# A change to a kernel

A Trainium2 kernel in raw Bass. Each change is traced through the code before it is run; then its result is given, and at the end why.

## The inputs

From the reference program:

~~~python
D_MODEL = 1024
BATCH = 1
SEQ = 1024
DEPTH = 1
HEAD_DIM = 64
N_HEADS_NSA = 8
N_KV_NSA = 2
GROUP = N_HEADS_NSA // N_KV_NSA
N_HEADS_FOX = 8
D_NSA = N_HEADS_NSA * HEAD_DIM
D_KV_NSA = N_KV_NSA * HEAD_DIM
D_FOX = N_HEADS_FOX * HEAD_DIM
CMP_BLOCK = 32
CMP_STRIDE = 16
CMP_RATIO = CMP_BLOCK // CMP_STRIDE
CMP_HIDDEN = 128
SLC_BLOCK = 64
TOP_N = 16
WINDOW = 512
NSA_Q_BLOCK = 64
Q_BLOCK = 128
ROPE_THETA = 500000.0
ROPE_DIM = HEAD_DIM // 4
D_FF = 2816
N_MOD = 9
RMS_EPS = 1e-6
NEG_INF = -1e30
FORCE_SCORE = 1e4
IN_SIZES = (D_NSA, D_KV_NSA, D_KV_NSA, D_KV_NSA, D_KV_NSA, D_KV_NSA, D_KV_NSA,
            3 * N_HEADS_NSA, D_FOX, D_FOX, D_FOX, N_HEADS_FOX, D_MODEL, D_MODEL)
D_IN = sum(IN_SIZES)
kernel_name = "macaron_nsa_fox_hybrid_adaln"
_drawn_inputs = setup_inputs
def setup_inputs(seed: int = 0) -> dict:
    key = jax.random.key(seed)
    ks = jax.random.split(key, 32)
    L, D = DEPTH, D_MODEL
    def w(k, shape, fan_in, mult=1.0):
        return jax.random.normal(k, shape, jnp.float32) * (mult * fan_in ** -0.5)
    def gain(k, shape):
        return 1.0 + 0.05 * jax.random.normal(k, shape, jnp.float32)
    return {
        'x': jax.random.normal(ks[0], (BATCH, SEQ, D), jnp.float32),
        'c': jax.random.normal(ks[1], (BATCH, D), jnp.float32),
        'positions': (jnp.arange(SEQ, dtype=jnp.int32)[None, :]
                      + jax.random.randint(ks[2], (BATCH, 1), 0, 1024, dtype=jnp.int32)),
        'w_ada': w(ks[3], (L, D, N_MOD * D), D, 0.5),
        'b_ada': 0.02 * jax.random.normal(ks[4], (L, N_MOD * D), jnp.float32),
        'g_ffn1': gain(ks[5], (L, D)),
        'w_gate1': w(ks[6], (L, D, D_FF), D),
        'w_up1': w(ks[7], (L, D, D_FF), D),
        'w_down1': w(ks[8], (L, D_FF, D), D_FF),
        'g_mix': gain(ks[9], (L, D)),
        'w_in': w(ks[10], (L, D, D_IN), D),
        'b_forget': 3.0 + 0.5 * jax.random.normal(ks[11], (L, N_HEADS_FOX), jnp.float32),
        'pe_ck': 0.5 * jax.random.normal(ks[12], (L, CMP_BLOCK, HEAD_DIM), jnp.float32),
        'w1_ck': w(ks[13], (L, CMP_BLOCK * HEAD_DIM, CMP_HIDDEN), CMP_BLOCK * HEAD_DIM),
        'w2_ck': w(ks[14], (L, CMP_HIDDEN, HEAD_DIM), CMP_HIDDEN),
        'pe_cv': 0.5 * jax.random.normal(ks[15], (L, CMP_BLOCK, HEAD_DIM), jnp.float32),
        'w1_cv': w(ks[16], (L, CMP_BLOCK * HEAD_DIM, CMP_HIDDEN), CMP_BLOCK * HEAD_DIM),
        'w2_cv': w(ks[17], (L, CMP_HIDDEN, HEAD_DIM), CMP_HIDDEN),
        'w_up_nsa': w(ks[18], (L, D_NSA, D), D_NSA),
        'w_up_fox': w(ks[19], (L, D_FOX, D), D_FOX),
        'w_o': w(ks[20], (L, D, D), D),
        'g_ffn2': gain(ks[21], (L, D)),
        'w_gate2': w(ks[22], (L, D, D_FF), D),
        'w_up2': w(ks[23], (L, D, D_FF), D),
        'w_down2': w(ks[24], (L, D_FF, D), D_FF),
        'g_final': gain(ks[25], (D,)),
    }
def setup_inputs(seed=0):
    import zlib
    import numpy as np
    out = dict(_drawn_inputs(seed))
    spreads = {}
    factors = {'b_ada': 3.886,
     'g_ffn1': 6.812,
     'g_mix': 8.0,
     'b_forget': 3.86,
     'pe_ck': 8.0,
     'w1_ck': 5.323,
     'w2_ck': 5.494,
     'g_ffn2': 7.317,
     'pe_cv': 6.234}
    for name, (base, spread) in spreads.items():
        noise = np.random.default_rng([zlib.crc32(name.encode()), seed]).standard_normal(out[name].shape)
        drawn = base * np.exp(spread * noise) if base else spread * noise
        out[name] = __import__('jax').numpy.asarray(drawn.astype(out[name].dtype))
    for name, factor in factors.items():
        out[name] = (out[name] * factor).astype(out[name].dtype)
    return out
~~~

## The kernel

This version passes the check below. Parts that the changes do not touch are left out, as marked.

~~~python
from contextlib import ExitStack
import concourse.bass as bass
from concourse import mybir
F32 = mybir.dt.float32
F32R = mybir.dt.float32r
BF16 = mybir.dt.bfloat16
I32 = mybir.dt.int32
ALU = mybir.AluOpType
ACT = mybir.ActivationFunctionType
AX = mybir.AxisListType
P = 128
D = 1024
T = 1024
NT = D // P
HALF = 512
# ... lines 16 to 67 left out
        before = [o for o in owner[at:at + n] if o is not None]
# ... lines 69 to 112 left out
PAIRS = NF // 2
# ... lines 114 to 132 left out
D_PRODUCTS = (1, 7, 6, 5, 3, 4, 2)
D_BANKS = {**{j: (6, 7, 0, 1) for j in (1, 6, 5, 3, 2)}, **{j: (2, 3, 5, 4) for j in (7, 4)}}
D_GROUPS = [(j, k, min(2, PAIRS - k)) for j in D_PRODUCTS for k in range(0, PAIRS, 2)]
D_PER = len(D_GROUPS) // len(D_PRODUCTS)
D_N = len(D_GROUPS)
D_UNITS = ([(g, k, m) for g, (_, k0, n) in enumerate(D_GROUPS[:-2]) for k in range(k0, k0 + n) for m in range(4)]
           + [(g, k, m) for m in range(4) for g in (D_N - 2, D_N - 1) for k in range(D_GROUPS[g][1], sum(D_GROUPS[g][1:]))])
DOWN_AT = {(D_GROUPS[g][0], k, m): at + 1 for at, (g, k, m) in enumerate(D_UNITS)}
DOWN_DONE = [max(at + 1 for at, e in enumerate(D_UNITS) if e[0] == g) for g in range(D_N)]
D_LOADED = (6, 3, 4, 2)
D_IN = [16 * sum(1 + (D_GROUPS[i][0] in D_LOADED) for i in range(g % 3, g + 1, 3)) for g in range(D_N)]
# ... lines 144 to 146 left out
D_SUM_AT = [sum(D_SUM_OPS.get(j, 0) for j, _, _ in D_GROUPS[:g + 1]) for g in range(D_N)]
# ... lines 148 to 177 left out
GATES_T, KC_T, VC_T = range(3)
# ... lines 179 to 183 left out
M_RING = 5
# ... lines 185 to 239 left out
def build(nc, aps, outs):
    ctx = ExitStack()
    with ctx:
# ... lines 243 to 291 left out
        down_w = [(rt(a), rt(a + 1)) for a in (18, 22, 8)]
        down_a = [(rt(a), rt(a + 1)) for a in (20, 24, 10)]
        down_a_raw = [ft(8), ft(9), ft(10)]
# ... lines 295 to 303 left out
        def down_source(g):
            j, k, n = D_GROUPS[g]
# ... lines 306 to 428 left out
        def ffn_sems():
            one = {n: sem(f"f_{n}") for n in ("wh", "wl", "mm", "ws", "half", "seed", "p7", "u3", "c22", "sil", "act",
                                                 "dh", "dl", "ah", "al", "dn", "x", "xin", "ts")}
# ... lines 432 to 434 left out
        fsem = [both, both]
        once = {"wh": N_PROD, "wl": N_PROD, "mm": N_PROD, "ws": 8 * (PAIRS - 1) + D_SUM_AT[-1], "half": 4, "seed": 2 * (PAIRS - 1), "p7": 2 * (PAIRS - 1),
                "u3": 2 * (PAIRS - 1), "c22": 2 * (PAIRS - 1),
                "sil": 4 * PAIRS, "act": 4 * PAIRS, "ts": 4 * PAIRS, "dh": D_N, "dl": D_N, "ah": D_N, "al": D_N, "dn": len(D_UNITS), "x": X_DONE,
                "xin": 16 * NT, "row0": 16, "raw": 16 * PAIRS}
        st_once = [64 * PAIRS] + [16 * PAIRS] * 3
        dg_once = [D_IN[D_N - 3 + k] for k in range(3)]
# ... lines 442 to 445 left out
        fbase = [{**{n: f * (c + mix_counts.get(n, 0)) for n, c in once.items()}, "dg": [f * c for c in dg_once],
# ... lines 447 to 493 left out
        def o_out(og):
            e = upper_heads(og)
            if og < 2 * NT:
                return o_st[e][:, 0:HALF], o_st[e][:, HALF:T]
            h, half = divmod(og - 2 * NT, 2)
            return [t[4 + h // 2][e * HD:(e + 1) * HD, halves(half)] for t in (o_hi, o_lo)]
        def col(s, k=1):
            return slice(s % A_COLS, s % A_COLS + k)
        POOL_SUMS, DVE_SUMS = (1, 2, 3, 5), (6, 7)
        def square_used(e, k, j):
            h, n = divmod(j, NT)
            if k == 2:
                j = O_SUM_OF.get(j, j)
                sums, name = (O_SUM_P, "sp") if j in O_SUM_P else (O_SUM_D, "sd")
                e.wait_ge(nsem[name], (SUM_P if j in O_SUM_P else SUM_D)[k] + sums.index(j) + 1)
            elif n in (4, 6, 7):
                e.wait_ge(nsem["sd"], SUM_D[k] + 2 * h + (2 if n == 7 else 1))
            else:
                e.wait_ge(nsem["sp"], SUM_P[k] + 4 * h + (0, 0, 1, 2, 0, 3)[n] + 1)
        a_of = {1: (0, 0), 2: (0, 1), 4: (1, 1), 5: (1, 0), 6: (0, 0), 3: (0, 1)}
        def source_of(g):
            p, b, q = PRODUCTS[g]
            if p == 0:
                return quad_a[b][q // 10 - 1, q % 10 - 1]
            return s3[:] if q == 7 else quad_a[b][a_of[q]]
        def mix_source(g):
            u, i = divmod(g, 7)
            q = UNIT[i]
            return s3[:] if q == 7 else quad_a[u % 2][a_of[q]]
        def p7_of(u):
            return sg_t[1] if M_UNITS[u][0] == "M" else p7_mix[u % 2]
        def piece_source(u, j):
            return (bank_a[u % 2], p7_of(u), bank_e[u % 2], bank_b[u % 2])[j]
        def factor(u, j):
            kind, m = M_UNITS[u]
            return SCALE if (kind == "R" and m > 0) or (kind == "F" and M_PIECES[j][0] == 0) else 1.0
        def chunk(q, i):
            n, h = {1: (i, 0), 2: (4 + i, 0), 8: (i, 1), 7: (i, 1), 6: (i, 1), 5: (i, 0), 4: (4 + i, 0), 3: (4 + i, 1)}[q]
            return x[:, n, halves(h)]
        def x_count(q, i):
            return 4 * X_ORDER.index(q) + i + 1
        def p7_of_pair(p, b):
            return p7_up if b == UP else x[:, 4, halves(1)] if p == 1 else p7_gate
        def pair_loaded(e, f, p, b, row=1):
            s, z = fsem[f], fbase[f]
            if p == 0:
                e.wait_ge(s["row0"][b], z["row0"] + 16)
            if p > 0 or row == 1:
                e.wait_ge(s["raw"][b], z["raw"] + 16 * (p + 1))
        block = ctx.enter_context(nc.Block())
        w_pair = [(aps["wg1"], aps["wu1"]), (aps["wg2"], aps["wu2"])]
        w_even, w_odd = [aps["we1"], aps["we2"]], [aps["wo1"], aps["wo2"]]
        @block.sync
        def _(sp):
            sp.dma_start(c_raw[:], aps["c"]).then_inc(s_small, 16)
            sp.dma_start(b_ada[:], aps["b_ada"]).then_inc(s_small, 16)
            sp.dma_start(gains[:], aps["gains"]).then_inc(s_small, 16)
            for tile, name in ((rope_k, "rope_k"), (pe2, "pe2"), (b_fg, "b_fg"), (w2_f, "w2")):
                sp.dma_start(tile[:], aps[name]).then_inc(s_small, 16)
            def pair_load(f, p, b):
                sp.dma_start(pair_raw[b], w_pair[f][b][2 * p:2 * p + 2].rearrange("r p c -> p r c")).then_inc(fsem[f]["raw"][b], 16)
            def pair_row(f, b, row):
                sp.dma_start(pair_raw[b][:, row], w_pair[f][b][row]).then_inc(fsem[f][("row0", "raw")[row]][b], 16)
            def ada(j, m):
                sp.dma_start(ada_raw[m % 4], aps["w_ada"][m * P:(m + 1) * P, j * D:(j + 1) * D]).then_inc(s_ada[m % 4], 16)
            def act_store(f, p, q):
                s, z = fsem[f], fbase[f]
                sp.wait_ge(s["act"], z["act"] + 4 * p + ACT_ORDER[p].index(q) + 1)
                sp.dma_start(act_d[{1: 0, 3: 1, 2: 2}[q], p], act_q[q]).then_inc(s["st"][q], 16)
            def sum_stores(f, p):
                s, z = fsem[f], fbase[f]
                for i, j in enumerate(D_SUM):
                    sp.wait_ge(s["ts"], z["ts"] + 4 * p + i + 1)
                    sp.dma_start(act_d[j - 1, p], act_t[j]).then_inc(s["st"][0], 16)
            def down_even(f, i):
                k, n = 2 * i, min(2, PAIRS - 2 * i)
                sp.dma_start(down_e(k, n), w_even[f][k:k + n].rearrange("k p c -> p k c")).then_inc(s_ada[2 + i], 16)
            def down_load(f, g):
                s, z = fsem[f], fbase[f]
                j, k, n = D_GROUPS[g]
                if g >= 3:
                    sp.wait_ge(s["al"], z["al"] + g - 2)
                if j in D_LOADED:
                    sp.dma_start(split2(down_w_raw[g % 3], n), w_odd[f][0 if j in (3, 2) else 1, k:k + n].rearrange("k p c -> p k c")
                                 ).then_inc(s["dg"][g % 3], 16)
                if j in D_QUAD:
                    sp.wait_ge(s["st"][D_QUAD[j]], z["st"][D_QUAD[j]] + 16 * (k + n))
                else:
                    sp.wait_ge(s["st"][0], z["st"][0] + 64 * (k + n))
                sp.dma_start(split2(down_a_raw[g % 3], n), act_d[j - 1, k:k + n].rearrange("k p t -> p k t")).then_inc(s["dg"][g % 3], 16)
            def gate_up_loads(f, k):
                s, z = fsem[f], fbase[f]
                last = PAIRS - 1
                for p in range(PAIRS):
                    sp.wait_ge(s["wl"], z["wl"] + LAST_OF[p][GATE] + 1)
                    if p < last:
                        pair_load(f, p + 1, GATE)
                    else:
                        down_load(f, 0)
                        down_load(f, 1)
                    if f == 0 and 2 <= p <= 8:
                        for m in range(4, 8):
                            sp.wait_ge(s_ada_used, ADA0 + 8 * (p - 2) + m - 3)
                            ada(p, m)
                    if p > 0:
                        sum_stores(f, p - 1)
                    if p == last:
                        sp.wait_ge(s["mm"], z["mm"] + AT[last, UP, 1] + 1)
                        down_even(f, 0)
                    sp.wait_ge(s["wl"], z["wl"] + LAST_OF[p][UP] + 1)
                    if p < last:
                        pair_load(f, p + 1, UP)
                    else:
                        down_load(f, 2)
                    if f == 0 and 1 <= p <= 7:
                        if p == 1:
                            sp.wait_ge(nsem["hl"], HL[k] + 4 * len(X_ORDER))
                        for m in range(4):
                            if p > 1:
                                sp.wait_ge(s_ada_used, ADA0 + 8 * (p - 2) + m + 5)
                            ada(p + 1, m)
                    if p < last:
                        for q in ACT_ORDER[p][1:]:
                            act_store(f, p, q)
                sp.wait_ge(s["mm"], z["mm"] + AT[last, UP, 6] + 1)
                down_even(f, 1)
                sp.wait_ge(s["mm"], z["mm"] + AT[last, UP, 2] + 1)
                down_even(f, 2)
                down_even(f, 3)
                down_load(f, 3)
                act_store(f, last, 3)
                act_store(f, last, 2)
                sp.wait_ge(s["mm"], z["mm"] + AT[last, UP, 3] + 1)
                down_even(f, 4)
                act_store(f, last, 1)
                down_load(f, 4)
                down_even(f, 5)
                if f == 0:
                    sp.dma_start(part_f.bitcast(I32), aps["pos"].partition_broadcast(P)).then_inc(q_["pos"], 16)
                sum_stores(f, last)
                down_load(f, 5)
            def down_loads(f, k, stores=False):
                s, z = fsem[f], fbase[f]
                if f == 0:
                    sp.wait_ge(s_mod_mm, N_MOD)
                sp.wait_ge(nsem["hl"], HL[k] + 4 * len(X_ORDER))
                for n in range(NT):
                    if n == 6:
                        sp.wait_ge(s["st"][0], z["st"][0] + 64 * PAIRS)
                    sp.dma_start(x[:, n, :], aps["xT"][n] if f == 0 else x_d[n]).then_inc(s["xin"], 16)
                    if n in (3, 5):
                        down_load(f, 6 + n // 5)
                for g in range(8, D_N):
                    down_load(f, g)
                    if f == 0 and g == 14:
                        sp.dma_start(plain_raw[GATES_T], aps["wmix"][GATES_T]).then_inc(m_["raw0"], 16)
                    if f == 0 and g == 31:
                        sp.wait_ge(both["wl"], mb["wl"] + 2)
                        sp.dma_start(plain_raw[KC_T], aps["wmix"][KC_T]).then_inc(m_["raw0"], 16)
                    if f == 0 and g == 35:
                        for n in range(NT):
                            sp.wait_ge(s["x"], z["x"] + x_at_count(X_POS.index(n)))
                            sp.dma_start(x_d[n, :, halves(0)], x[:, n, halves(0)]).then_inc(s_spill[0], 16)
                    if f == 0 and g == 39:
                        sp.wait_ge(both["wl"], mb["wl"] + 4)
                        sp.dma_start(plain_raw[VC_T], aps["wmix"][VC_T]).then_inc(m_["raw1"], 16)
# ... lines 660 to 695 left out
            sp.wait_ge(both["al"], D_N)
# ... lines 697 to 864 left out
        def _(act):
# ... lines 866 to 896 left out
            def x_high(k, q, i):
# ... lines 898 to 900 left out
                else:
                    if i == 0 and q in (4, 5):
                        act.wait_ge(both["mm"], mb["mm"] + M_PLAIN if k == 1 else fbase[k // 2]["mm"] + (4 if q == 4 else 8))
                    act.wait_ge(s["t"], x_sum_at(k, {7: 3, 6: 2, 5: 1, 4: 4}[q], i))
                act.copy(x_hi[k][q][:, i], chunk(q, i)).then_inc(s["hh"], 1)
            def weight_high(f, g):
                s, z = fsem[f], fbase[f]
# ... lines 908 to 914 left out
            def taken(f, g):
                s, z = fsem[f], fbase[f]
# ... lines 917 to 947 left out
            def down_high(f, g):
                s, z, (j, k, n), slot = fsem[f], fbase[f], D_GROUPS[g], g % 3
# ... lines 950 to 957 left out
                else:
                    act.wait_ge(s["dg"][slot], z["dg"][slot] + D_IN[g])
                act.copy(split2(down_w[slot][0], n), down_source(g)).then_inc(s["dh"], 1)
                act.wait_ge(s["dg"][slot], z["dg"][slot] + D_IN[g])
                act.copy(down_a[slot][0][:, 0:n * HALF], down_a_raw[slot][:, 0:n * HALF]).then_inc(s["ah"], 1)
            def plain_taken(f, i):
                s, z = fsem[f], fbase[f]
# ... lines 965 to 1015 left out
            def down(f, k, early, tail=None):
                ready = x_added(fbase[f]["x"], both["x"])
                for g in range(3, D_N):
# ... lines 1019 to 1023 left out
                    if f == 0 and g == 25:
                        plain_high(GATES_T)
# ... lines 1026 to 1033 left out
                    if f == 0 and g == 34:
                        plain_high(KC_T)
# ... lines 1036 to 1054 left out
            def plain_high(e):
                if e == GATES_T:
                    act.wait_ge(m_["raw0"], 16)
                elif e == KC_T:
                    act.wait_ge(m_["raw0"], 32)
                else:
                    act.wait_ge(both["dn"], DOWN_DONE[D_N - 3])
# ... lines 1062 to 1178 left out
            def mix_first():
# ... lines 1180 to 1189 left out
                act.activation(gate_f[:, halves(0)], ps_at(plain_bank[GATES_T][0]), ACT.Sigmoid).then_inc(q_["gsg"], 1)
# ... lines 1191 to 1205 left out
                act.activation(gate_f[:, halves(1)], ps_at(plain_bank[GATES_T][1]), ACT.Sigmoid).then_inc(q_["gsg"], 1)
# ... lines 1207 to 1210 left out
                for h in range(NH):
                    act.copy(gate_f[0:8, halves(h)], ps_at(plain_bank[GATES_T][h])[0:8]).then_inc(q_["gsg"], 1)
                act.wait_ge(nsem["t"], x_sum_at(1, 2, 1))
                for h in range(NH):
                    act.copy(kc_raw[h], ps_at(plain_bank[KC_T][h])).then_inc(m_["ev"], 1)
# ... lines 1216 to 1390 left out
            out_weight_high(9)
            for i in range(4):
                out_x_high(4, i)
            for g in range(5, O_LATE):
                out_taken(g)
                for later in O_WEIGHT_STEP.get(g, ()):
                    out_weight_high(later)
                for j in O_SQ_STEP.get(g, ()):
                    out_square(j)
                if g == 20:
                    root_table()
            std(2, 0)
            out_square(13)
            for g in range(4):
                weight_high(1, g)
            shifted(2, 0)
            act.wait_ge(osem["mm"], O_LATE)
            x_high(2, 1, 0)
            out_square(15)
            out_square(12)
            shifted(2, 1)
            x_high(2, 1, 1)
            out_square(14)
            for m in range(2, 4):
                shifted(2, m)
                x_high(2, 1, m)
            shifted(2, 4)
            x_high(2, 2, 0)
            std(2, 1)
            for g in range(4, PRELUDE):
                weight_high(1, g)
            first_pair(1, 2)
            gate_up(1)
            down(1, 3, final)
            std(3, 1)
            for m in (13, 14, 15):
                final(m)
        @block.gpsimd
        def _(pool):
            pool.memset(ones_f[:], 1.0).then_inc(s_const, 1)
            pool.memset(eps[:], EPS).then_inc(s_const, 1)
            pool.wait_ge(s_const, 2)
            pool.tensor_copy(ones_r[:], ones_f[:]).then_inc(s_const, 1)
            pool.memset(zero[:], 0.0).then_inc(q_["const"], 1)
            pool.memset(ident_f[:], 0.0).then_inc(q_["const"], 1)
            pool.wait_ge(q_["const"], 2)
            pool.affine_select(out=ident_f[:], in_=ident_f[:], compare_op=ALU.not_equal, fill=1.0, base=0,
                               pattern=[[-1, P]], channel_multiplier=1).then_inc(q_["const"], 1)
            def square_sum(k, j):
                s = nsem
                h, n = divmod(j, NT)
                i = POOL_SUMS.index(n)
                pool.wait_ge(s["sq"], SQ[k] + j + 1)
                if i > 0:
                    pool.wait_ge(s["sp"], SUM_P[k] + 4 * h + i)
                pool.tensor_tensor(sum_p[h], sq_f[(j - 1) % 3] if n == 1 else sum_p[h], sq_f[j % 3], ALU.add).then_inc(s["sp"], 1)
            def out_square_sum(j):
                s, before = nsem, O_SUM_P.index(j)
                pool.wait_ge(s["sq"], SQ[2] + O_SQ.index(j) + 1)
                if before > 0:
                    pool.wait_ge(s["sp"], SUM_P[2] + before)
                square = sq_f[O_SQ.index(j) % 3]
                pool.tensor_tensor(sum_p[0], sq_f[O_SQ.index(0) % 3] if j == 1 else sum_p[0], square, ALU.add).then_inc(s["sp"], 1)
            def scaled(k, m, u=None):
                s = nsem
                n, h = m % NT, m // NT
                u = m if u is None else u
                pool.wait_ge(s["rstd"], 2 * k + h + 1)
                if u >= 2:
                    pool.wait_ge(s_fin_a, u - 1)
                pool.tensor_tensor(nrm_u[u % 2], x[:, n, halves(h)], rstd_of[k][:, halves(h)], ALU.mult).then_inc(s["u"], 1)
            def scaled_x(k, m):
                s = nsem
                n, h = SOURCE[m]
                if m in (0, NT):
                    pool.wait_ge(s["rstd"], 2 * k + h + 1)
                    if k > 0:
                        pool.wait_ge(s_spill[h], 128 * k)
                pool.tensor_tensor(x[:, n, halves(h)], x[:, n, halves(h)], rstd_of[k][:, halves(h)], ALU.mult).then_inc(s["u"], 1)
            def weight_low(f, g):
# ... lines 1471 to 1487 stand in the diff
            def plain_low(e):
                for k in range(2):
                    pool.wait_ge(both["wh"], mb["wh"] + 2 * e + k + 1)
                    a = rt(plain_at[e][k])
                    pool.tensor_tensor(a[:, HALF:T], plain_raw[e][:, halves(k)], a[:, 0:HALF].bitcast(F32), ALU.subtract).then_inc(both["wl"], 1)
            def mix_weight_low(g):
                s = both
                pool.wait_ge(s["wh"], mb["wh"] + M_PLAIN + g + 1)
                pool.tensor_tensor(m_lo[g % M_RING], mix_source(g), m_hi[g % M_RING].bitcast(F32), ALU.subtract).then_inc(s["wl"], 1)
            for m in range(NT):
                scaled_x(0, m)
            for g in range(PRELUDE):
                weight_low(0, g)
            for m in range(NT, 16):
                scaled_x(0, m)
            for g in range(PRELUDE, N_PROD):
                weight_low(0, g)
            down(0, 1)
            for m in range(NT, 2 * NT):
                scaled_x(1, m)
            def own(n, ins):
                ins.then_inc(s_mask, 1)
                pool.wait_ge(s_mask, n)
            def attention_masks():
                pool.wait_ge(q_["cmp"], chain("cm2", 1))
                pool.wait_ge(m_["pair"], 128)
                own(1, pool.memset(cmp_mask, NEG))
                own(2, pool.memset(masks[:, 2048:2304], 0.0))
                for g in range(2):
                    m = cmp_mask.rearrange("p (g i e c) -> p g i e c", g=2, i=NT, e=2)[:, g, :, g, :]
                    own(3 + 2 * g, pool.memset(m, 0.0))
                    own(4 + 2 * g, pool.affine_select(out=m, in_=m, compare_op=ALU.is_ge, fill=NEG, base=-31,
                                                      pattern=[[P, NT], [-16, HD]], channel_multiplier=1))
                own(7, pool.affine_select(out=causal, in_=causal, compare_op=ALU.is_ge, fill=NEG, base=0,
                                          pattern=[[-1, P]], channel_multiplier=1))
                own(8, pool.affine_select(out=far_edge, in_=far_edge, compare_op=ALU.is_ge, fill=NEG, base=-1,
                                          pattern=[[1, P]], channel_multiplier=-1))
                own(9, pool.tensor_copy(ident_b, ident_f[:]))
                pool.wait_ge(q_["gt"], 1)
                own(10, pool.affine_select(out=gate_t[:, 0, 0:24:3], in_=gate_t[:, 0, 0:24:3], compare_op=ALU.is_ge, fill=0.0, base=-31,
                                           pattern=[[0, 8]], channel_multiplier=1))
            for g in range(M_PROD):
                mix_weight_low(g)
                if g in (18, 24, 30, 36):
                    k = (18, 24, 30, 36).index(g)
                    pool.wait_ge(m_["w1h"], k + 1)
                    pool.tensor_tensor(w1_lo, w1_raw, w1_hi.bitcast(F32), ALU.subtract).then_inc(m_["w1l"], 1)
                if g == 50:
                    attention_masks()
            def up_low(m):
                pool.wait_ge(osem["hu"], m + 1)
                hi, lo = w_up_t[m % 2]
                pool.tensor_tensor(lo, x[:, m, :], hi.bitcast(F32), ALU.subtract).then_inc(osem["lu"], 1)
            def out_act(m):
                pool.wait_ge(osem["pa"], m + 1)
                pool.wait_ge(osem["pb"], m + 1)
                for h in (1, 0):
                    pool.tensor_tensor(x[:, m, halves(h)], x[:, m, halves(h)], part[:, halves(h)], ALU.add).then_inc(osem["act"], 1)
            def out_weight_low(g):
                s = osem
                pool.wait_ge(s["wh"], g + 1)
                pool.tensor_tensor(o_w_lo[g], o_quad(*O_ORDER[g]), o_w_hi[g].bitcast(F32), ALU.subtract).then_inc(s["wl"], 1)
            def constant_rows(at):
                pool.wait_ge(asem["sd"], a_packs_of(3 * NT - 1))
                pool.wait_ge(asem["sc"], 12 * NT + 12)
                pool.wait_ge(asem["ol"], A_POOL[:at].count("O"))
                for k, tile in enumerate((q2_f[0], k2_f[0], q2_f[1], k2_f[1])):
                    pool.memset(tile[HD:HD + 4].bitcast(F32), 1.0).then_inc(s_fill, 1)
                    pool.wait_ge(s_fill, k + 1)
            def scale(s, lows):
                kind, g, i, br = A_UNITS[s // 4]
                c = g * 12 + s % 4 * 3 + br if kind == "N" else None
                if lows > 0:
                    pool.wait_ge(asem["ol"], lows)
                pool.wait_ge(asem["ri"], A_SUM_OF[s] + 1)
                pool.tensor_scalar(p_at(s), p_at(s), rinv[:, col(s)], 1.0 if c is None else gate_t[:, i, c:c + 1], ALU.mult,
                                   ALU.mult).then_inc(asem["sc"], 1)
            def o_low(og, scaled):
                pool.wait_ge(asem["oh"], og + 1)
                pool.wait_ge(asem["sc"], scaled)
# ... lines 1568 to 1595 left out
            for m in range(2):
                scaled_x(2, m)
                weight_low(1, 2 + m)
            for m in range(2, 6):
                scaled_x(2, m)
            for g in range(4, PRELUDE, 2):
                weight_low(1, g)
                weight_low(1, g + 1)
                scaled_x(2, 4 + g // 2)
            for m in range(8, 16):
                scaled_x(2, m)
# ... lines 1607 to 1609 left out
            for m in range(13, 16):
                scaled(3, m, m - 5)
        @block.vector
        def _(dve):
            def square_sum(k, j):
                s = nsem
                h, n = divmod(j, NT)
                dve.wait_ge(s["sq"], SQ[k] + j + 1)
                if n == 6:
                    if h == 1:
                        dve.wait_ge(s["mm"], 2 * k + 1)
                    dve.tensor_tensor(sum_d, sq_f[(j - 2) % 3], sq_f[j % 3], ALU.add).then_inc(s["sd"], 1)
                else:
                    dve.wait_ge(s["sd"], SUM_D[k] + 2 * h + 1)
                    dve.tensor_tensor(sum_d, sum_d, sq_f[j % 3], ALU.add).then_inc(s["sd"], 1)
# ... lines 1625 to 1664 left out
            def weight_sum(f, p, b, n):
                s, z, a = fsem[f], fbase[f], quad_a[b]
# ... lines 1667 to 1682 left out
            def act_sum(f, p, i):
                s, z, j = fsem[f], fbase[f], D_SUM[i]
# ... lines 1685 to 1692 left out
            def taken(f, g):
                s, z = fsem[f], fbase[f]
# ... lines 1695 to 1723 left out
                w, ms = ada_first[:, 16 * j + m, :], ADA_DVE[j]
                at = ms.index(m)
                dve.wait_ge(s_ada[4 * j + m // 2], 16)
                if at == 0:
                    dve.tensor_scalar(ada_acc[j], w, c_act[:, m:m + 1], None, ALU.mult).then_inc(s_ada_used, 1)
                else:
                    dve.wait_ge(s_ada_used, at + (0 if j == SC1 else len(ADA_DVE[SC1])))
                    out = ada_sum[j] if m == ms[-1] else ada_acc[j]
                    dve.scalar_tensor_tensor(out, w, c_act[:, m:m + 1], ada_acc[j], ALU.mult, ALU.add).then_inc(s_ada_used, 1)
            def squares_paired(i):
                dve.wait_ge(nsem["sq"], 2 * i + 2)
                dve.tensor_tensor(x_sq[2 * i], x_sq[2 * i], x_sq[2 * i + 1], ALU.add).then_inc(s_x_sq, 1)
            def mod_start(j, out):
                dve.wait_ge(s_mod_mm, MOD_ORDER.index(j) + 1)
                dve.tensor_copy(mods[:, j, :], out).then_inc(s_mods, 1)
            def mod(j, out):
                dve.wait_ge(s_mod_mm, j + 1)
                dve.tensor_tensor(mods[:, j, :], out, b_ada[:, j, :], ALU.add).then_inc(s_mods, 1)
                if j in (GA1, GA3):
                    dve.wait_ge(s_mods, MOD_AT[j, 0])
                    dve.tensor_scalar(mods_half[:, j, :], mods[:, j, :], 0.5, None, ALU.mult).then_inc(s_mods, 1)
            def plain_taken(f, i):
                s, z = fsem[f], fbase[f]
                q = (0, 2, 1, 3)[i]
                if i < 2:
                    dve.wait_ge(s["half"], z["half"] + 2 * i + 2)
                else:
                    dve.wait_ge(s["mm"], z["mm"] + AT[0, UP, (12, 22)[i - 2]] + 1)
                dve.wait_ge(s["sil"], z["sil"] + i + 1)
                dve.tensor_tensor(act_q[q], ps_at((2, 3, 6, 7)[i]), act_q[q], ALU.mult).then_inc(s["act"], 1)
            def first_pair(f, k):
                for q in (2, 8):
                    for i in range(1 if (k, q) == (2, 2) else 0, 4):
                        x_low(k, q, i)
                for i in range(4):
                    x_low(k, 3, i)
                    t1_t3(k, i)
                weight_sum(f, 1, GATE, 3)
                weight_sum(f, 1, GATE, 1)
                for i in range(4):
                    x_low(k, 7, i)
                    t2(k, i)
                    if i == 1:
                        weight_sum(f, 1, GATE, 2)
                plain_taken(f, 0)
                plain_taken(f, 1)
                for i in range(4):
                    x_low(k, 6, i)
                for i in range(4):
                    t4(k, i)
                weight_sum(f, 1, GATE, 4)
                for i in range(4):
                    x_low(k, 5, i)
                taken(f, 10)
                weight_sum(f, 1, UP, 3)
                for i in range(4):
                    x_low(k, 4, i)
                weight_sum(f, 1, UP, 1)
                plain_taken(f, 2)
                plain_taken(f, 3)
            def gate_up(f):
                for g in range(PRELUDE, N_PROD):
                    if g > PRELUDE and g - 1 != AT[1, GATE, 6]:
                        taken(f, g - 1)
                    p, b, q = PRODUCTS[g]
                    if f == 0 and 3 <= p <= 9 and (b, q) == (GATE, 1):
                        mod(p - 1, ps_mod)
                    for e in W_SUMS.get(g, ()):
                        weight_sum(f, *e)
                    if f == 0 and 2 <= p <= 8 and UNIT.index(q) < 4:
                        ada(p, 4 * b + UNIT.index(q))
                    if b == GATE:
                        for i in ({4: (0, 1), 3: (2, 3)} if p == 1 else {5: (0, 1), 3: (2, 3)}).get(q, ()):
                            act_sum(f, p - 1, i)
                    if p == PAIRS - 1 and b == UP:
                        for t in {5: (0,), 3: (1,)}.get(q, ()):
                            down_low(f, t)
                taken(f, N_PROD - 1)
                down_low(f, 2)
                for i in range(4):
# ... lines 1804 to 1815 stand in the diff
                e0, e1 = e[:, :, 0:HALF], e[:, :, HALF:T]
                if j == 7:
                    dve.wait_ge(s_ada[2 + k // 2], e_loaded(f, k // 2))
                    if g >= D_PER + 3:
                        dve.wait_ge(s["dl"], z["dl"] + g - 2)
                    dve.tensor_tensor(raw, e0, e1, ALU.subtract).then_inc(s["ws"], 1)
                elif j == 6:
                    dve.wait_ge(s["dg"][slot], z["dg"][slot] + D_IN[g])
                    dve.tensor_tensor(e1, e1, raw, ALU.add).then_inc(s["ws"], 1)
                    dve.wait_ge(s["ws"], at - 1)
                    dve.tensor_tensor(e0, e1, e0, ALU.subtract).then_inc(s["ws"], 1)
                elif j == 3:
                    dve.wait_ge(s["ws"], z["ws"] + 8 * (PAIRS - 1) + D_SUM_AT[4 * D_PER - 1])
                    dve.wait_ge(s["dg"][slot], z["dg"][slot] + D_IN[g])
                    dve.tensor_tensor(raw, raw, e0, ALU.subtract).then_inc(s["ws"], 1)
            def add_x(f, i, m, gate):
                s, z, (j, r, h) = fsem[f], fbase[f], D_EVACS[i]
                n = 4 * r + m
                xs = x[:, n, halves(h)]
                dve.wait_ge(s["dn"], z["dn"] + DOWN_AT[j, PAIRS - 1, m])
                before = {3: 2, 5: 1, 6: 0}.get(i)
                if before is not None:
                    dve.wait_ge(s["x"], z["x"] + 4 * before + m + 1)
                dve.scalar_tensor_tensor(xs, ps_at(D_BANKS[j][m]), gate[:, n:n + 1], xs, ALU.mult, ALU.add).then_inc(s["x"], 1)
            def rope_tables():
                steps = [0]
                def own(ins):
                    steps[0] += 1
                    ins.then_inc(q_["own"], 1)
                    dve.wait_ge(q_["own"], steps[0])
                dve.wait_ge(q_["pos"], 16)
                own(dve.tensor_copy(ang, part_f.bitcast(I32)))
                yield
                own(dve.tensor_scalar(ang, ang, rope_k[:, 0:1], 1.0, ALU.mult, ALU.mult))
                yield
                for k in range(2):
                    r = (rope_s, rope_c)[k]
                    own(dve.tensor_scalar(turns, ang, 0.15915494309189535, (0.0, 0.25)[k], ALU.mult, ALU.add))
                    yield
                    own(dve.tensor_scalar(turns, turns, 1.0, ROUND, ALU.mult, ALU.add))
                    yield
                    own(dve.tensor_scalar(turns, turns, 1.0, -ROUND, ALU.mult, ALU.add))
                    yield
                    for n in range(3):
                        own(dve.tensor_scalar(part_f, turns, -TWO_PI_PARTS[n], 1.0, ALU.mult, ALU.mult))
                        yield
                        own(dve.tensor_tensor(r, ang if n == 0 else r, part_f, ALU.add))
                        yield
                    if k == 1:
                        own(dve.tensor_scalar(r, r, 1.0, 1.5707963267948966, ALU.mult, ALU.add))
                        yield
                    dve.tensor_scalar(r, r, 3.1415925, -3.1415925, ALU.min, ALU.max).then_inc(q_["rope"], 1)
                    yield
            def down(f, k, gate):
                s, z = fsem[f], fbase[f]
                tables = rope_tables() if f == 0 else None
                steps = {4: 2, 5: 2, **{i: 1 for i in range(6, 13)}, 18: 2, 20: 2, 21: 3, 22: 3, 23: 2}
                for g in range(3, D_N):
                    if g == 7:
                        dve.wait_ge(s["xin"], z["xin"] + 128)
                    if g in D_EVAC_AT:
                        for m in range(4):
                            add_x(f, D_EVAC_AT[g], m, gate)
                    if g == 32:
                        square_sum(k, 6)
                        square_sum(k, 7)
                    if g == 34:
                        reciprocal(k, 0)
                    if g + 1 < D_N:
                        down_sums(f, g + 1)
                    down_low(f, g)
                    if f == 0:
                        if g == 4:
                            for q in range(1, 4):
                                dve.wait_ge(s["st"][q], z["st"][q] + 16 * PAIRS)
                        for _ in range(steps.get(g, 0)):
                            next(tables, None)
                        if g == 28:
                            dve.wait_ge(q_["sin"], 2)
                            dve.tensor_scalar(rope_s, rope_s, rope_k[:, 1:2], 1.0, ALU.mult, ALU.mult).then_inc(q_["rope"], 1)
# ... lines 1896 to 1901 left out
                square_sum(k, 14)
                square_sum(k, 15)
# ... lines 1904 to 2310 left out
        def _(pe):
# ... lines 2312 to 2361 left out
            def bank_ready(f, g):
                s, z = fsem[f], fbase[f]
# ... lines 2364 to 2377 left out
            def gate_up(f, k):
                s, z = fsem[f], fbase[f]
# ... lines 2380 to 2418 left out
            def down(f, norm):
                s, z = fsem[f], fbase[f]
                for g in range(D_N - 2):
# ... lines 2422 to 2425 left out
                down_ready(f, D_N - 2)
                down_ready(f, D_N - 1)
                down_units(f, norm, [e for e in D_UNITS if e[0] >= D_N - 2])
            def down_ready(f, g):
                s, z = fsem[f], fbase[f]
                pe.wait_ge(s["dl"], z["dl"] + g + 1)
                pe.wait_ge(s["al"], z["al"] + g + 1)
            def down_bank(f, norm, j, m):
                s, z = fsem[f], fbase[f]
# ... lines 2435 to 2444 left out
            def down_units(f, norm, units):
                for g, k, m in units:
                    j, k0, n = D_GROUPS[g]
                    (w_hi, w_lo), (a_hi, a_lo) = down_w[g % 3], down_a[g % 3]
# ... lines 2449 to 2451 left out
                    wh, wl = (t[:, c + m * P:c + (m + 1) * P] for t in (w_hi, w_lo))
                    hi, lo = a_hi[:, c:c + HALF], a_lo[:, c:c + HALF]
                    pe.matmul(out, wh, hi, start=k == 0 and j in (1, 7, 2), stop=False, skip_group_check=True)
                    pe.matmul(out, wh, lo, start=False, stop=False, skip_group_check=True)
                    pe.matmul(out, wl, hi, start=False, stop=k == PAIRS - 1, skip_group_check=True).then_inc(fsem[f]["dn"], 1)
# ... lines 2457 to 2497 left out
            def mix():
                for g in range(M_PROD):
# ... lines 2500 to 2523 left out
                    hi, lo, slot = x_hi[1][q], x_lo[1][q], g % M_RING
                    for k in range(4):
                        if u == 0:
                            pe.wait_ge(nsem["hl"], HL[1] + x_count(q, k))
                        wh, wl = m_hi3[slot][:, k], m_lo3[slot][:, k]
# ... lines 2529 to 2780 left out
~~~

## The check

Each version is built for the chip and then run in the instruction-level simulator with its race detector on. The run must end, and the outputs must be finite and agree with the reference within bounds. A version can fail by a data race, a semaphore race, a deadlock, NaN or inf, wrong values, a read of memory that it has not written, or a refusal by the build. The simulator fills memory that was never written with NaN and refuses most reads of bytes that still belong to an earlier tile.

## Change 1, to the kernel above

~~~diff
--- before.py
+++ after.py
@@ -1471,17 +1471,28 @@
                 s, z, slot = fsem[f], fbase[f], SLOTS[g]
                 pool.wait_ge(s["wh"], z["wh"] + g + 1)
                 pool.tensor_tensor(prod_lo_t[slot], source_of(g), prod_hi_t[slot].bitcast(F32), ALU.subtract).then_inc(s["wl"], 1)
+            def down_act_low(f, g):
+                s, z, n, slot = fsem[f], fbase[f], D_GROUPS[g][2], g % 3
+                a_hi, a_lo = down_a[slot]
+                pool.wait_ge(s["ah"], z["ah"] + g + 1)
+                pool.tensor_tensor(a_lo[:, 0:n * HALF], down_a_raw[slot][:, 0:n * HALF], a_hi[:, 0:n * HALF].bitcast(F32),
+                                   ALU.subtract).then_inc(s["al"], 1)
             def down(f, k):
-                if k == 1:
-                    plain_low(GATES_T)
-                for n in POOL_SUMS:
-                    square_sum(k, n)
-                if k == 1:
-                    plain_low(KC_T)
-                for m in range(NT):
-                    (scaled_x if k == 1 else scaled)(k, m)
-                for n in POOL_SUMS[:3]:
-                    square_sum(k, NT + n)
+                for g in range(D_N):
+                    down_act_low(f, g)
+                    if k == 1 and g == 25:
+                        plain_low(GATES_T)
+                    if g == 31:
+                        for n in POOL_SUMS:
+                            square_sum(k, n)
+                    if k == 1 and g == 34:
+                        plain_low(KC_T)
+                    if 35 <= g < 39:
+                        for m in (2 * (g - 35), 2 * (g - 35) + 1):
+                            (scaled_x if k == 1 else scaled)(k, m)
+                    if g == 40:
+                        for n in POOL_SUMS[:3]:
+                            square_sum(k, NT + n)
                 if k == 1:
                     plain_low(VC_T)
                 square_sum(k, NT + POOL_SUMS[3])
@@ -1804,12 +1815,9 @@
                     act_sum(f, PAIRS - 1, i)
             def down_low(f, g):
                 s, z, (j, k, n), slot = fsem[f], fbase[f], D_GROUPS[g], g % 3
-                (w_hi, w_lo), (a_hi, a_lo) = down_w[slot], down_a[slot]
+                w_hi, w_lo = down_w[slot]
                 dve.wait_ge(s["dh"], z["dh"] + g + 1)
                 dve.tensor_tensor(split2(w_lo, n), down_source(g), split2(w_hi, n).bitcast(F32), ALU.subtract).then_inc(s["dl"], 1)
-                dve.wait_ge(s["ah"], z["ah"] + g + 1)
-                dve.tensor_tensor(a_lo[:, 0:n * HALF], down_a_raw[slot][:, 0:n * HALF], a_hi[:, 0:n * HALF].bitcast(F32),
-                                  ALU.subtract).then_inc(s["al"], 1)
             def down_sums(f, g):
                 s, z, (j, k, n), slot = fsem[f], fbase[f], D_GROUPS[g], g % 3
                 e, raw, at = down_e(k, n), split2(down_w_raw[slot], n), z["ws"] + 8 * (PAIRS - 1) + D_SUM_AT[g]
~~~

### Trace

1. The diff, hunk by hunk.
- Pool, new `down_act_low(f, g)`: reads `down_a_raw[g % 3]` and `a_hi`, writes `a_lo` of `down_a[g % 3]`, waits `ah`, increments `al`.
- Pool, `down(f, k)`: becomes a loop over `g in range(D_N)`. `plain_low(GATES_T)` goes to g 25, four square sums to 31, `plain_low(KC_T)` to 34, eight `scaled_x`/`scaled` to 35 to 38, and three square sums to 40.
- DVE, `down_low(f, g)`: loses the wait on `ah`, the subtraction into `a_lo` and the `al` increment. It keeps the `dh` wait, the `w_lo` subtraction and the `dl` increment.

2. Sizes. D_FF = 2816 gives 22 blocks of 128. With NF = 22, PAIRS = 11, so each product has six groups (five of 2, one of 1), D_PER = 6 and D_N = 42. Groups 0-5 are product 1, 6-11 product 7, 12-17 product 6, 18-23 product 5, 24-29 product 3, 30-35 product 4, 36-41 product 2. NF's own line is left out, but PAIRS = 11 also fits `down_even` indices 0 to 5. The `al` total remains D_N, so `once["al"]` and `sp.wait_ge(both["al"], D_N)` still match; now Pool is its only incrementer.

3. Operand legality of the new instruction. `down_a_raw`, `a_hi` and `a_lo` come from `ft(...)` and `rt(...)`, which Pool already uses as SBUF operands (`a = rt(plain_at[e][k])` in `plain_low`). No PSUM operand enters. `a_hi` is read under `.bitcast(F32)` and `a_lo` is written through its float32r tile, as the removed DVE line did. Nothing is objectionable here.

4. Is `a_hi`/`a_raw` written before Pool reads? ACT waits `s["dg"][slot]` at `D_IN[g]`, copies raw to `a_hi` and then increments `ah`. Pool waits `ah >= z + g + 1`. For g = 0 that is z+1, for g = 20 z+21, for g = 41 z+42. The wait covers both the load (through ACT) and `a_hi`. It closes.

5. Does PE still see finished operands? `down_ready` waits `dl >= z+g+1` and, separately, `al >= z+g+1`. PE therefore does not rely on the two having been one engine's work. It closes.

6. Which other reader relies on `al`? SP's `down_load`: `if g >= 3: sp.wait_ge(s["al"], z["al"] + g - 2)`. For g = 3 it waits z+1, for g = 12 z+10, for g = 30 z+28: that is, `down_act_low` of group g-3 finished. Then the load writes two buffers of the slot: `down_w_raw[g % 3]` where `j in D_LOADED`, and `down_a_raw[g % 3]` always.
For `down_a_raw` the readers of group g-3 are ACT's copy and Pool's subtraction, and `al` follows both. That half is ordered.

7. For `down_w_raw`, is every reader of group g-3 finished when `al` reaches g-2? A DVE reader of it, where `down_source(g-3)` returns `down_w_raw`, is `down_low(g-3)`, with `dl` as the only semaphore on its completion. Before the change the `al` increment came from DVE itself, from an instruction after that read in the queue; the VectorE queue is strict FIFO by the Trainium skill's TensorE page, so `al` stood for both. Now `al` comes from Pool and rests on `ah` alone.

8. A concrete trip: f = 0, g = 12, product 6, which is in D_LOADED, slot 0. Group 9 is product 7, also slot 0. For product 7 `down_sums` does `dve.tensor_tensor(raw, e0, e1, ALU.subtract)` with `raw = split2(down_w_raw[slot], n)`. The body of `down_source` is left out, but the difference that DVE writes in raw has no printed use other than as the weight of group 9; `down_sums` for products 6 and 3 reads raw only after a reload or for its own group. So `down_low(9)` reads `down_w_raw[0]`.
SP before the load of group 12: `al >= z+10`. Chain behind it: Pool's `down_act_low(9)`, from `ah >= z+10`, from ACT's `down_high(9)`. DVE's read of group 9: `dh >= z+10`, from the same `down_high(9)`.

9. Could an omitted ACT wait put `dl` of group 9 before `ah` of group 9? `dl` 9 itself needs `dh` 9. Between the `dh` increment and the `ah` copy the printed lines hold just `act.wait_ge(s["dg"][slot], ...)`, a wait on loads. Any wait in the omitted lines 950-957 stands before the `dh` increment, so it cannot include `dl` 9. Pool's earlier trips give only older groups. PE's `dn` for group 9 does follow `dl` 9, but ACT first needs that for group 12's `down_high`, after the load. So no edge runs from DVE's read to SP's DMA.

10. Does another SP wait supply it? In `down_load(12)` the `st` wait comes after the weight DMA and before the activation DMA, and it counts act stores from gate/up. The `x` loads and `hl` waits precede group 8. Group 11's load waits for `al` only up to `z+9`. Nothing mentions `dl` or `ws`. The race stands: DMA write of `down_w_raw[0]` against DVE read of `down_w_raw[0]`.

11. Is it repeated? Group 30 (product 4) loads into slot 0 after `al >= z+28`, while DVE's `down_low(27)` reads the raw that `tensor_tensor(raw, raw, e0, ALU.subtract)` of product 3 produced. Groups 13, 14 and 31, 32 likewise. In actual time DVE also carries `add_x`, rope steps and the next group's `down_sums` between its lows, whereas Pool has just one subtraction for these trips, so DVE may truly lag. GpSimd's two-input elementwise is slower, but that is no order.

12. Deadlock in the Pool loop. At g 25, `plain_low(GATES_T)` needs ACT's `plain_high` and SP's load made at its g 14: earlier. At 31, Pool has released `al` through 31; DVE waits at its g 32 for squares 6 and 7 with `dl` likewise through 31, so Pool asks no more of ACT than DVE does. At 34, KC_T's load waits `wl` from Pool's g 25. At 35, `rstd` comes from DVE's g 34, and the spill from SP's g 35, which needs `al` of 33. These close. At 36 to 38 in the second FFN `scaled` waits `s_fin_a`, and at 40 the squares of half 1; the ACT positions are left out, so no cycle is shown.

13. Weighing. Nothing is refused, and no cycle is established. The missing edge from DVE's weight read to the reload of `down_w_raw` is unordered on every schedule, first at group 12 of the first FFN, well before any output could be compared. The forecast is a data race.

Verdict before the run: it fails with a data race (chance of passing: 4 in 100).

### Result

The version failed with a data race.

~~~text
RaceCondition: Single-core race (core 0)
WRITE(f_w_55) without proper synchronization with prior op READ(f_w_55) which is DVE instruction #369, but this WRITE is only synchronized with DVE instructions through #365. The current op is SDMA packets on HWDGE queue of SP (qSPDynamicHW) engines 0,1,2,3,4,5,6,7,8,9,10,11,12,13,14,15 (#203 on engine 0).
Prior Instruction I-9611 : DVE TensorTensor wait:S[f_dh]>=10 out=[dt.float32r@r_main_set+19456:[[28672, 128], [1, 1024]]] in=[dt.float32@f_w_55_set:[[3072, 128], [1, 1024]], dt.float32@r_main_set+18432:[[28672, 128], [1, 1024]]] op=AluOpType.subtract  update:S[f_dl]++1
Current Instruction I-443 :  SP DMACopy wait:S[f_al]>=10 out=[dt.float32@f_w_55_set:[[3072, 128], [512, 2], [1, 512]]] in=[dt.float32@in_wo1_set+720896:[[512, 128], [65536, 2], [1, 512]]] queue=qSPDynamicHW mode=Copy oob_is_err=True cce_op=AluOpType.bypass single_packet=False ant_dge_precooked=True  update:S[f_dg0]+=16
~~~

## Trying a fix

Steps 7 and 8 found it: the part of f_w_55 in the message is slot 0's `down_w_raw`, the reload has only `f_al >= 10`, and DVE #369 is `down_low(9)`. `down_load` must also wait for `dl`; SP's closing `both["al"]` wait lost the same edge, so mend it too.

~~~diff
--- before.py
+++ after.py
@@ -574,4 +574,5 @@
                 if g >= 3:
                     sp.wait_ge(s["al"], z["al"] + g - 2)
+                    sp.wait_ge(s["dl"], z["dl"] + g - 2)
                 if j in D_LOADED:
                     sp.dma_start(split2(down_w_raw[g % 3], n), w_odd[f][0 if j in (3, 2) else 1, k:k + n].rearrange("k p c -> p k c")
@@ -695,4 +696,5 @@
                     sp.dma_start(qk_d[k][n, :, halves(h)], st_f[j][:, halves(k)]).then_inc(m_st[j], 16)
             sp.wait_ge(both["al"], D_N)
+            sp.wait_ge(both["dl"], D_N)
             mix_pair(0)
             for m, n in enumerate(X_POS):
~~~

For group 12 the added wait is `dl >= 10`, which is the completion of the racing read; later reloads follow the same count. No new cycle is expected: the old `al` increment already stood behind the same `dl` work. After the first FFN `dl` reaches D_N, 42, like `al`. What remains is the Pool loop's order against left-out ACT waits, and left-out users of the tiles that relied on DVE writing `a_lo`. A pass is likelier than not. Chance of passing: 77 in 100.

The patched version deadlocked.

~~~text
DeadlockException: Deadlock detected!
simulate(): machine quiescent with 16 timeline(s) still parked — deadlock:
  Core 0: ACT waits for PL, PL waits for ACT.
  Core 0: ACT is stuck at I-2725 (Activation, kernel.py:878): n_sp (Sem124) is 0 and must be >= 1. PL I-7169 (TensorTe
~~~

### A second try, on top of the first

The `f_w_55` race no longer shows, so the first cause held; a deadlock that it hid shows. The message, cut after `TensorTe`, has ACT waiting for `n_sp` 1 while Pool waits for ACT. The count 0 means that `square_sum(1, 1)` has not completed. Likely ACT is at square 3, which must reuse square 0's buffer, ahead of an `ah` that Pool awaits: change 1 put these sums behind `down_act_low(31)`, hence behind `ah >= 32`. ACT's square positions are left out, so no later trip is provably safe. An x half should be complete only after its second addition, `D_EVACS[3]`, likely product 5, groups 18 to 23. Pool can therefore take groups 0 to 23, then the old sums; DVE takes 24 to 41, after `al >= z+24`.

~~~diff
--- before.py
+++ after.py
@@ -1481,19 +1481,16 @@
                                    ALU.subtract).then_inc(s["al"], 1)
             def down(f, k):
-                for g in range(D_N):
+                for g in range(4 * D_PER):
                     down_act_low(f, g)
-                    if k == 1 and g == 25:
-                        plain_low(GATES_T)
-                    if g == 31:
-                        for n in POOL_SUMS:
-                            square_sum(k, n)
-                    if k == 1 and g == 34:
-                        plain_low(KC_T)
-                    if 35 <= g < 39:
-                        for m in (2 * (g - 35), 2 * (g - 35) + 1):
-                            (scaled_x if k == 1 else scaled)(k, m)
-                    if g == 40:
-                        for n in POOL_SUMS[:3]:
-                            square_sum(k, NT + n)
+                if k == 1:
+                    plain_low(GATES_T)
+                for n in POOL_SUMS:
+                    square_sum(k, n)
+                if k == 1:
+                    plain_low(KC_T)
+                for m in range(NT):
+                    (scaled_x if k == 1 else scaled)(k, m)
+                for n in POOL_SUMS[:3]:
+                    square_sum(k, NT + n)
                 if k == 1:
                     plain_low(VC_T)
@@ -1821,4 +1818,11 @@
                 dve.wait_ge(s["dh"], z["dh"] + g + 1)
                 dve.tensor_tensor(split2(w_lo, n), down_source(g), split2(w_hi, n).bitcast(F32), ALU.subtract).then_inc(s["dl"], 1)
+                if g >= 4 * D_PER:
+                    a_hi, a_lo = down_a[slot]
+                    if g == 4 * D_PER:
+                        dve.wait_ge(s["al"], z["al"] + g)
+                    dve.wait_ge(s["ah"], z["ah"] + g + 1)
+                    dve.tensor_tensor(a_lo[:, 0:n * HALF], down_a_raw[slot][:, 0:n * HALF], a_hi[:, 0:n * HALF].bitcast(F32),
+                                      ALU.subtract).then_inc(s["al"], 1)
             def down_sums(f, g):
                 s, z, (j, k, n), slot = fsem[f], fbase[f], D_GROUPS[g], g % 3
~~~

Pool ends its 24 trips before any square should wait for a sum, and the later Pool work regains its old order, so the cycle opens. The `al` total stays 24 + 18 = 42. DVE's wait for 24 puts its increments after all of Pool's, so no count mixes. The risk is a left-out square placed earlier than product 5's end, or a left-out tile user that relied on DVE writing `a_lo` for the first groups. A pass is likely. Chance of passing: 84 in 100.

The patched version passed the check.

The pass confirms that the race and the deadlock are gone; the patched version was not run on a chip. It does not test the patch's hunks singly, nor the guess at ACT's square positions and product 5, which rests on left-out lines. One round of `add_x` writes four of a half's eight tiles (`n = 4 * r + m`), so `D_EVACS[3]` covers four tiles and not the x half that the second try names. The patch cures both faults but gives up part of the change: groups 24 to 41 return to DVE. The `dl` wait also orders groups outside `D_LOADED`, more than the reload needs. From group 27 on, and at SP's closing wait, it adds no order, since there the counted `al` is again raised by DVE behind the same `dl` work.

## Why change 1 failed

The rule comes from the code: a reload of a slot must wait for every engine's read of what the slot held. In the passing kernel DVE raised `al` behind its own weight subtraction, and by the Trainium skill's TensorE page VectorE's queue is strict FIFO, so `al` also covered that read. Raised by Pool behind `ah`, it no longer did.

The deadlock has a second rule: an instruction that another engine needs must not stand in a FIFO queue behind a wait that the other engine can satisfy only after it has that instruction's result. Before the change no Pool sum stood behind an `ah` wait. The message prints ACT's wait, `n_sp` at least 1, but is cut before Pool's. ACT's position is left out too, so an `ah` as Pool's wait is likely and not shown.

A chip would be exposed to the race too (not run): engines synchronize only through semaphores, so a lagging DVE could subtract from overwritten weights, giving a wrong low part.

The trace in hindsight. The forecast of a data race was right, and steps 7 and 8 decided it. Step 8 inferred what `down_source` returns for product 7; the failing run's read settles it. Step 11's later pairs recount correctly (30 against 27, threshold 28), but no run shows them.

Step 12 missed the second fault. Its "Pool asks no more of ACT than DVE does" at 31 overlooks that ACT may need Pool's sums before it can go on, since `sq_f` has three slots. The first try's run deadlocked with ACT waiting for `n_sp`, so "These close" does not hold as a whole, and step 13's "no cycle is established" only reflected what was printed. The patched version passes with the first of those sums behind 24 trips of Pool's loop instead of 32, which agrees with that reading without proving ACT's position.

To carry over. When an instruction on a FIFO engine moves to another engine together with its semaphore, check every wait on that semaphore for reads and writes by the instructions left behind that it had covered through queue order. Check as well that the receiving engine's other work is not now queued behind waits that depend on it.
